# A change to a kernel

A Trainium2 kernel in Tile. Each change is traced through the code before it is run; then its result is given, and at the end why.

## The inputs

From the reference program:

~~~python
D_MODEL = 1024
BATCH = 1
SEQ = 1024
DEPTH = 1
CTX_LEN = 256
GRID_W = 64
RET_HEADS = 4
RET_DK = 128
RET_DV = 128
RET_QK = RET_HEADS * RET_DK
RET_V = RET_HEADS * RET_DV
DIFF_HEADS = 4
DIFF_HD = 64
DIFF_DV = 2 * DIFF_HD
DIFF_QK = DIFF_HEADS * 2 * DIFF_HD
DIFF_V = DIFF_HEADS * DIFF_DV
MIX_WIDTH = RET_V + DIFF_V
IN_COLS = 2 * RET_QK + 2 * RET_V + 2 * DIFF_QK + DIFF_V
D_FF = 2816
CONV_WIDTH = 3
CHUNK = 128
Q_BLOCK = 128
ROPE_BASE = 10000.0
EPS = 1e-6
GN_EPS = 1e-5
N_MOD = 6
kernel_name = "hybrid_retention_diffattn_dit_layer"
_drawn_inputs = setup_inputs
def setup_inputs(seed: int = 0) -> dict:
    key = jax.random.key(seed)
    ks = jax.random.split(key, 20)
    f32 = jnp.float32
    D = D_MODEL
    a = 5.0 + jnp.arange(RET_HEADS, dtype=f32)
    base_logit = jnp.log(2.0 ** a - 1.0)
    return {
        "x": jax.random.normal(ks[0], (BATCH, SEQ, D), f32),
        "c": jax.random.normal(ks[1], (BATCH, D), f32),
        "ctx": jax.random.normal(ks[2], (BATCH, CTX_LEN, D), f32),
        "c_ctx": jax.random.normal(ks[3], (D,), f32),
        "w_mod": jax.random.normal(ks[4], (DEPTH, D, N_MOD * D), f32) * (0.5 * D ** -0.5),
        "b_mod": jax.random.normal(ks[5], (DEPTH, N_MOD * D), f32) * 0.02,
        "norm1_g": 1.0 + 0.02 * jax.random.normal(ks[6], (DEPTH, D), f32),
        "w_in": jax.random.normal(ks[7], (DEPTH, D, IN_COLS), f32) * D ** -0.5,
        "ret_decay_logit": base_logit[None, None, :] + 0.1 * jax.random.normal(ks[8], (DEPTH, 2, RET_HEADS), f32),
        "ret_gn_g": 1.0 + 0.02 * jax.random.normal(ks[9], (DEPTH, 2, RET_V), f32),
        "diff_lambda": 0.1 * jax.random.normal(ks[10], (DEPTH, 4, DIFF_HD), f32),
        "diff_subln_g": 1.0 + 0.02 * jax.random.normal(ks[11], (DEPTH, DIFF_V), f32),
        "w_out": jax.random.normal(ks[12], (DEPTH, MIX_WIDTH, D), f32) * MIX_WIDTH ** -0.5,
        "norm2_g": 1.0 + 0.02 * jax.random.normal(ks[13], (DEPTH, D), f32),
        "w_up": jax.random.normal(ks[14], (DEPTH, D, 2 * D_FF), f32) * D ** -0.5,
        "conv_w": jax.random.normal(ks[15], (DEPTH, CONV_WIDTH, 2 * D_FF), f32) * CONV_WIDTH ** -0.5,
        "conv_b": 0.02 * jax.random.normal(ks[16], (DEPTH, 2 * D_FF), f32),
        "w_down": jax.random.normal(ks[17], (DEPTH, D_FF, D), f32) * D_FF ** -0.5,
        "final_g": 1.0 + 0.02 * jax.random.normal(ks[18], (D,), f32),
    }
def setup_inputs(seed=0):
    import zlib
    import numpy as np
    out = dict(_drawn_inputs(seed))
    spreads = {}
    factors = {'norm1_g': 6.214,
     'ret_gn_g': 8.0,
     'diff_lambda': 5.072,
     'diff_subln_g': 8.0,
     'norm2_g': 8.0,
     'conv_b': 8.0,
     'final_g': 2.903}
    for name, (base, spread) in spreads.items():
        noise = np.random.default_rng([zlib.crc32(name.encode()), seed]).standard_normal(out[name].shape)
        drawn = base * np.exp(spread * noise) if base else spread * noise
        out[name] = __import__('jax').numpy.asarray(drawn.astype(out[name].dtype))
    for name, factor in factors.items():
        out[name] = (out[name] * factor).astype(out[name].dtype)
    return out
~~~

## The kernel

This version passes the check below. Parts that the changes do not touch are left out, as marked.

~~~python
import itertools
from contextlib import ExitStack, nullcontext
import concourse.bass as bass
import concourse.tile as tile
from concourse import mybir
from concourse._compat import with_exitstack
F32 = mybir.dt.float32
F32R = mybir.dt.float32r
BF16 = mybir.dt.bfloat16
AF = mybir.ActivationFunctionType
ALU = mybir.AluOpType
AX = mybir.AxisListType
PSUM = bass.MemoryType.PSUM
DRAM = bass.MemoryType.DRAM
P = 128
D = 1024
KD = D // P
L = 1024
NT = L // P
LC = 256
NTC = LC // P
LK = LC + L
NKT = LK // P
H = 4
DFF = 2816
NF = DFF // P
EPS = 1e-6
GN_EPS = 1e-5
LAMBDA_INIT = 0.2
RET_SCALE = 128.0 ** -0.5
DIFF_SCALE = 64.0 ** -0.5
COL_C = 0
COL_BMOD = 16
COL_N1 = 64
COL_N2 = 72
COL_SUB = 80
COL_CW = 84
COL_CB = COL_CW + 132
NCOLS = COL_CB + 44
SQP = float(P) ** 0.5
K_ID = 0
K_REL = K_ID + P
K_Q = K_REL + 2 * H * P
K_M = K_Q + 2 * H * P
K_K = K_M + 2 * P
NCONST = K_K + 2 * H
R_BMOD = 0
R_GN = 6144
R_FG = R_GN + 1024
R_DEC = R_FG + 1024
# ... lines 51 to 57 stand in the diff
OPS = dict(S="scores", M="least", E="exp", R="ratio", C="combine", T="turn", K="turned", V="values", O="out", Q="square", f="rstd", n="norm", Y="final", h="high", l="low")
TAU = dict(S0=0.6383, M0=1.1607, E0=1.3358, S1=0.0000, M1=0.2496, E1=0.5394, R=1.5264, C=1.9075, T0=2.7282, K0=2.9894, T1=2.0034, K1=2.3845, T2=2.5020, K2=2.8031, V0=3.2166, V1=3.3979, V2=3.4379, O=3.5960, Q=3.7453, f=4.1465, n=4.3243, Y=4.9985, h=5.1177, l=5.1770)
FORCE = (mybir.EngineType.PE, mybir.EngineType.DVE, mybir.EngineType.Activation, mybir.EngineType.SP)
def r32(ap):
    return ap.bitcast(F32)
@with_exitstack
def kernel_body(
    ctx: ExitStack,
    tc: tile.TileContext,
    x: bass.AP,
    ctxt: bass.AP,
    cols: bass.AP,
    rows: bass.AP,
    consts: bass.AP,
    rope: bass.AP,
    w_mod: bass.AP,
    w_mod2: bass.AP,
    w_in: bass.AP,
    w_out: bass.AP,
    w_up: bass.AP,
    w_down: bass.AP,
    out: bass.AP,
):
    nc = tc.nc
    mm = nc.tensor.matmul
    kp = ctx.enter_context(tc.tile_pool(name="kp", bufs=1))
    edge = ctx.enter_context(tc.tile_pool(name="edge", bufs=1, side="right"))
    dr = ctx.enter_context(tc.tile_pool(name="dr", bufs=1, space=DRAM))
    cl = kp.tile([P, NCOLS], F32, name="cl")
    nc.sync.dma_start(out=cl, in_=cols)
    def pad(pool, n):
        nc.vector.memset(pool.tile([P, n // 4], F32, name="pad", bufs=1), 0.0)
    pad(kp, 96)
    pad(edge, 224)
    ident = kp.tile([P, P], F32, name="ident")
    nc.sync.dma_start(out=ident, in_=consts[:, K_ID : K_ID + P])
    mhalf = kp.tile([P, 32], F32, name="mhalf")
    nc.vector.memset(mhalf, -0.5)
    ones = kp.tile([P, P], F32, name="ones")
    nc.vector.memset(ones, 1.0)
    def rsqrt(out_ap, in_ap, mul, eps, n):
        nc.vector.tensor_scalar(out=out_ap, in0=in_ap, scalar1=mul, scalar2=eps, op0=ALU.mult, op1=ALU.add)
        return nc.gpsimd.tensor_tensor(out=out_ap, in0=out_ap, in1=mhalf[:, :n], op=ALU.pow).ins
    def in_order(start, engines=FORCE, end=None):
        last = {}
        for ins in nc.cur_bb.bb.instructions[start:end]:
            if ins.engine not in engines:
                continue
            if ins.engine in last:
                tc.add_manual_dep(ins, last[ins.engine].name, mybir.DependencyInfo(mybir.DependencyClass.NoSync, mybir.DependencyReason.DATA), reason="order")
            last[ins.engine] = ins
    def passes(ps, lt, rt, first, last, more=False):
        lh, ll = lt
        rh, rl = rt
# ... lines 112 to 114 left out
    rqk_d = [dr.tile([P, NT, 4, P], F32, name=f"rqk{h}") for h in range(H)]
# ... lines 116 to 122 left out
    x1_d = [dr.tile([P, D], F32, name=f"x1d{t}") for t in range(NT)]
# ... lines 124 to 126 left out
    yr_d = [dr.tile([P, H, 2, 512], F32, name="yrd0"), dr.tile([P, H, 512], F32, name="yrd1")]
    t1_d = [dr.tile([P, 512], F32, name=f"t1d{c}") for c in range(4)]
# ... lines 129 to 134 left out
    with ExitStack() as p1:
# ... lines 136 to 138 left out
        raws = ExitStack()
        xr = raws.enter_context(tc.tile_pool(name="xr", bufs=1, side="right"))
# ... lines 141 to 169 left out
        def split_slice(raw, whi, wlo):
            nc.scalar.copy(whi, raw)
            nc.vector.tensor_tensor(out=wlo, in0=raw, in1=r32(whi), op=ALU.subtract)
        def stream_parts(b):
            sl = []
            def load():
                kk = len(sl)
                sl.append(slice_load(w_in[b][:, 2 * kk : 2 * kk + 2, :]))
                return sl[-1]
            def get(k, c0, c1):
                return tuple(t[:, k % 2, c0:c1] for t in sl[k // 2][1:])
            return get, load
        def stream_block(b):
            get, load = stream_parts(b)
            for _ in range(KD // 2):
                split_slice(*load())
            return get
# ... lines 187 to 207 left out
        def load_step(n):
            h, t = divmod(n, NT)
# ... lines 210 to 214 left out
        class Step:
            def __init__(self, n):
                self.h, self.t = divmod(n, NT)
                for m in range(n if n == 0 else n + 3, min(n + 4, H * NT)):
# ... lines 219 to 257 left out
            def gate(self):
# ... lines 259 to 262 left out
                self.pool_ins = nc.gpsimd.tensor_tensor(out=self.y, in0=self.y, in1=self.sg, op=ALU.mult).ins
            def turn(self):
# ... lines 265 to 268 left out
                if self.t >= 4:
# ... lines 270 to 272 left out
                    if c == P:
                        nc.sync.dma_start(out=yr_d[1][:, self.h, o : o + 2 * P], in_=steps["out"][:, 0, :])
# ... lines 275 to 279 left out
                nc.vector.tensor_tensor(out=lo, in0=pt, in1=r32(hi), op=ALU.subtract)
                if c == P:
                    nc.sync.dma_start(out=yr_d[0][:, self.h, :, o : o + 2 * P], in_=r32(steps["out"]))
# ... lines 283 to 294 left out
        def states_after(seq, waiting, ask):
            kv = ahead = prev = Sb = None
            for h, c in seq + [(None, None)]:
# ... lines 298 to 302 left out
                    ahead = h, c, kv[:, 0, c % 2, :], kv[:, 1, c % 2, :]
                if cur is not None:
                    hc, cc, kk, v = cur
                    pu = pst.tile([P, P], F32, name="pub", tag="tr")
                    mm(pu, kk, v, start=True, stop=True)
                    if cc == 1:
                        prev = None
                        Sb = sb.tile([P, NT, P], F32, name="Sb") if hc < H - 1 else rt.tile([P, NT, P], F32, name="Sb", bufs=1)
                        Sbs.append(Sb)
                    dst = rt.tile([P, P], F32, name="S0", tag="Sf") if cc == 1 else Sb[:, NT - 1 if cc == 0 else cc - 3, :]
                    state_step(dst, prev, pu, hc, 1)
                    prev = dst
                if c is not None:
                    yield
        def context_keys(h):
            steps["ctx"] = load_kvg(h, 0, "c", ROW_V, 2, 1)
        def outputs():
            n_steps = H * NT
            for n in range(-2, n_steps + 4):
                new = 0 <= n + 1 < n_steps
                if new:
                    steps[n + 1] = Step(n + 1)
                    steps[n + 1].score()
                if 0 <= n - 3 < n_steps:
                    steps[n - 3].turn()
                yield
                if 0 <= n < n_steps:
                    steps[n].output()
                yield
                if 0 <= n < n_steps and n % NT < NT - 1:
                    steps[n].update(steps[n + 1])
                if new and (n + 1) % NT == 0:
                    steps[n + 1].first_state()
                if 0 <= n + 2 < n_steps and (n + 2) % NT == 0:
                    context_keys((n + 2) // NT)
                if 0 <= n - 1 < n_steps:
                    steps[n - 1].gate()
                yield
        side = {"g": iter(()), "rate": 0.0, "due": 0.0}
        along = {"g": iter(()), "rate": 0.0, "due": 0.0}
        def tick():
            for one in (side, along):
                one["due"] += one["rate"]
                while one["due"] >= 1.0:
                    one["due"] -= 1.0
                    next(one["g"], None)
        def beside(g, rate, due=0.0):
            for _ in side["g"]:
                pass
            side.update(g=g, rate=rate, due=due)
        def weight_blocks():
            shared = rp.tile([P, 2, 2, 512], F32, name="g1", tag="rtab")
            g1 = shared[:, 0]
            nc.sync.dma_start(out=g1.rearrange("p n e -> p (n e)"), in_=g1_d)
# ... lines 357 to 388 stand in the diff
                for k in range(KD):
                    passes(pt, lhs(t, k), wget(k, 0, 512), k == 0, k == KD - 1)
                    tick()
                finish(t, pt)
        def store_to(dst, func=AF.Copy, scale=1.0, c0=0, center=False):
            def fin(t, pt):
                st = ev.tile([P, 4, P], F32, name="st", bufs=3)
                nc.scalar.activation(st.rearrange("p h e -> p (h e)"), pt, func, scale=scale)
                if center:
                    mu = ev.tile([P, 32], F32, name="mu")[:, 0:4]
                    nc.vector.tensor_reduce(out=mu, in_=st, axis=AX.X, op=ALU.add)
                    nc.vector.tensor_scalar(out=mu, in0=mu, scalar1=1.0 / P, scalar2=None, op0=ALU.mult)
                    nc.vector.tensor_tensor(out=st, in0=st, in1=mu.unsqueeze(2).to_broadcast([P, 4, P]), op=ALU.subtract)
                nc.sync.dma_start(out=dst(c0 + t), in_=st)
            return fin
        def context_decayed(t, pt):
            for d, row in enumerate((ROW_KF[1], ROW_KB)):
                st = ev.tile([P, 4, P], F32, name="st", bufs=3)
                nc.vector.scalar_tensor_tensor(out=st, in0=pt.rearrange("p (h e) -> p h e", e=P), scalar=RET_SCALE, in1=kd[:, :, d].unsqueeze(2).to_broadcast([P, H, P]), op0=ALU.mult, op1=ALU.mult)
                nc.sync.dma_start(out=kvg_d[0][:, :, row, t, :], in_=st)
        def decayed(xa, h, hf):
            o = er.tile([P, 4, 2, P], F32, name="xq", tag="xhl")
            for d in range(2):
                nc.gpsimd.tensor_tensor(out=o[:, :, d], in0=xa.rearrange("p (t l) -> p t l", l=P), in1=qd[:, h, d].unsqueeze(1).to_broadcast([P, 4, P]), op=ALU.mult)
            nc.sync.dma_start(out=rqk_d[h][:, 4 * hf : 4 * hf + 4, 2:4], in_=o)
        def split_store(src, dst):
            n = src.shape[-1]
            hl = er.tile([P, 2, 512], F32R, name="xhl")
            nc.scalar.copy(hl[:, 0, :n], src)
            nc.vector.tensor_tensor(out=hl[:, 1, :n], in0=src, in1=r32(hl[:, 0, :n]), op=ALU.subtract)
            newest["sp"] = nc.sync.dma_start(out=dst.rearrange("m p a l -> (m p) a l"), in_=r32(hl[:, :, :n])).ins
        def rotated(pt, dst, rtab, blk, scale, col0, h, hf):
            xa = er.tile([P, 512], F32, name="xa")
            xb = er.tile([P, 512], F32, name="xb")
            for q in range(P // blk):
                o = (q ^ 1) * blk
                nc.scalar.activation(xb[q * blk : (q + 1) * blk, :], pt[o : o + blk, :], AF.Copy, scale=scale)
            cs = rtab[:, 0, hf * 512 : (hf + 1) * 512]
            sn = rtab[:, 1, hf * 512 : (hf + 1) * 512]
            nc.vector.scalar_tensor_tensor(out=xa, in0=pt, scalar=scale, in1=cs, op0=ALU.mult, op1=ALU.mult)
            nc.vector.tensor_tensor(out=xb, in0=xb, in1=sn, op=ALU.mult)
            newest["dve"] = nc.vector.tensor_tensor(out=xa, in0=xa, in1=xb, op=ALU.add).ins
            c0 = col0 + hf * 512
            if blk == 32:
                split_store(xa, dst[h][:, :, :, c0 : c0 + 512])
            else:
                newest["sp"] = nc.sync.dma_start(out=dst[h][:, 4 * hf : 4 * hf + 4, :], in_=xa.rearrange("p (t l) -> p t l", l=P)).ins
            return xa
        def natural_copy(xa, h, hf):
            pk = pst.tile([P, 4, P], F32, name="pk", tag="tr")
            for i in range(4):
                nc.tensor.transpose(pk[:, i, :], xa[:, i * P : (i + 1) * P], ident)
            for d, row in enumerate((ROW_KF[0], ROW_KB)):
                st = ev.tile([P, 4, P], F32, name="st", bufs=3)
# ... lines 443 to 445 left out
        def transposed(wget, dst, rtab, blk, scale, col0, order, nat=False, also=None):
            todo = []
            for h, hf in order:
# ... lines 449 to 454 left out
                xa = rotated(pt, dst, rtab, blk, scale, col0, h, hf)
                if also:
                    also(xa, h, hf)
                if nat:
                    todo.append((xa, h, hf))
# ... lines 460 to 462 left out
        def after(engine):
            return tc.issue_after(newest[engine]) if engine in newest else nullcontext()
        def modulations():
# ... lines 466 to 474 left out
            for n in range(n_steps):
# ... lines 476 to 484 left out
                for _ in range(MOD_TICKS):
                    if done is not None and k > 0:
                        next(done, None)
                    yield
                if k == KD - 1:
                    done = modulated2(i)
            for _ in range(MOD_TICKS):
                yield
            yield from done
        def modulated2(i):
            acc = maccs.pop(i)
            if i in (0, 3):
                dst = g1_d if i == 0 else g2_d
                for n in range(2):
# ... lines 499 to 503 left out
                    yield
            else:
                pg = pst.tile([P, KD, 2], F32, name="pg2", tag="tr")
                for d in range(KD):
                    mm(pg[:, d, :], acc[:, d * P : (d + 1) * P], ones[:, 0:2], start=True, stop=True)
                    yield
# ... lines 510 to 516 left out
        with ExitStack() as p0:
# ... lines 518 to 558 left out
            def modulate(tiles, d, who, hi, lo):
# ... lines 560 to 569 left out
                eng.tensor_tensor(out=lo, in0=tmp[:, :n], in1=r32(hi), op=ALU.subtract)
# ... lines 571 to 574 left out
            wget, load = stream_parts(2)
# ... lines 576 to 589 left out
            def feature_low(d):
                nc.vector.tensor_tensor(out=hT[1][0][:, d, :], in0=xraw[:, d, :], in1=r32(hT[0][0][:, d, :]), op=ALU.subtract)
# ... lines 592 to 595 left out
            def second_half():
                rows = [xs[t] for t in range(4, 8)]
                for d in range(KD):
                    modulate(rows, d, 0, hT[0][1][:, d, :], hT[1][1][:, d, :])
                    yield
# ... lines 601 to 604 left out
            def context_rows():
                raws.close()
                cp = pctx.enter_context(tc.tile_pool(name="cp", bufs=1, side="right", reuse_waits="tile"))
                cT.extend(cp.tile([P, KD, LC], F32R, name=f"cT{a}") for a in range(2))
                for t, xt in enumerate(xc):
                    normalize(xt, t)
                    yield
                for d in range(KD):
                    modulate(xc, d, 1, cT[0][:, d, :], cT[1][:, d, :])
                    yield
# ... lines 615 to 619 left out
            raw, whi, wlo = load()
# ... lines 621 to 652 left out
            nc.vector.tensor_tensor(out=wlo[:, 0, :], in0=raw[:, 0, :], in1=r32(whi[:, 0, :]), op=ALU.subtract)
# ... lines 654 to 659 left out
            nc.vector.tensor_tensor(out=wlo[:, 1, :], in0=raw[:, 1, :], in1=r32(whi[:, 1, :]), op=ALU.subtract)
            in_order(start)
            slices = {1: load()}
# ... lines 663 to 667 left out
            for d in range(KD):
                sq = squared.get(d, (None,) * 3)
                if d < KD - 1:
# ... lines 671 to 673 left out
                    if d in (0, 2):
                        slices[2 + d // 2] = load()
# ... lines 676 to 684 left out
                if d < KD - 1:
# ... lines 686 to 690 left out
                    for t in {2: (4, 5), 3: (6,)}.get(d, ()):
# ... lines 692 to 699 left out
                    for t in {2: (4, 5), 3: (6, 7)}.get(d, ()):
# ... lines 701 to 710 left out
            natural(wget, lat_lhs, range(4, NT), keep_rv)
            beside(iter(()), 0.0)
            natural(wget, ctx_lhs, range(NTC), store_to(kvg_row(ROW_V), center=True))
        er = p1.enter_context(tc.tile_pool(name="er", bufs=2, reuse_waits="tile"))
# ... lines 715 to 739 left out
        with tc.tile_pool(name="rc0", bufs=1) as r0:
# ... lines 741 to 753 left out
            nc.vector.tensor_scalar(out=nlam, in0=ls[:, 1:2], scalar1=ls[:, 0:1], scalar2=LAMBDA_INIT, op0=ALU.subtract, op1=ALU.subtract)
# ... lines 755 to 799 left out
        along.update(g=weight_blocks(), rate=PREP_RATE, due=PREP_DUE)
        natural(wg, lat_lhs, range(NT), store_to(kvg_row(ROW_G), func=AF.Silu, c0=NTC))
        wg = stream_block(6)
        beside(outputs(), 1.05, -12.0)
        natural(wg, lat_lhs, range(NT), store_to(dv_row, c0=NTC))
        for _ in along["g"]:
            pass
        with tc.issue_after(steps[8].pool_ins):
# ... lines 808 to 816 left out
        def loads(name, bufs=1, **kw):
            return aload.enter_context(tc.tile_pool(name=name, bufs=bufs, side="right", reuse_waits="tile", **kw))
# ... lines 819 to 823 left out
        n_units = NT * H
        units = {}
        class Unit:
            def __init__(self, i):
                self.i = i
                self.h, self.qt = divmod(i, NT)
# ... lines 830 to 841 left out
            def exp(self, m):
                self.p[m] = al.tile([P, LK], F32, name=f"p{m}")
                self.exp_ins = nc.scalar.activation(self.p[m], self.pa[m][:, :LK], AF.Exp, scale=-1.0, bias=self.mt[:, m : m + 1], accum_out=self.s[:, m : m + 1]).ins
# ... lines 845 to 873 left out
            def rstd(self):
                nc.vector.scalar_tensor_tensor(out=self.ss, in0=self.e, scalar=EPS * P, in1=self.ss, op0=ALU.mult, op1=ALU.add)
                self.pool_ins = nc.gpsimd.tensor_tensor(out=self.ss, in0=self.ss, in1=mhalf[:, :1], op=ALU.pow)
            def norm(self):
                nc.scalar.activation(self.o, self.o, AF.Copy, scale=self.ss)
            def final(self):
                self.y = yraw("y12" if self.qt < 4 else "y22", self.h)[:, self.qt % 4 * P : (self.qt % 4 + 1) * P]
# ... lines 881 to 884 left out
            def low(self):
                if self.qt == 3:
                    opb[self.h] = op_tile("b", self.h)
                    nc.scalar.copy(opb[self.h][:, 0, :], yraw("y12", self.h))
                    later.append(dict(out=opb[self.h][:, 1, :], in0=yraw("y12", self.h), in1=r32(opb[self.h][:, 0, :]), op=ALU.subtract))
                if self.qt == 7:
                    s2, y22, y12 = (yraw(n, self.h) for n in ("s2", "y22", "y12"))
                    later.append(dict(out=s2, in0=y22, in1=yraw("s3", self.h), op=ALU.subtract))
                    later.append(dict(out=y12, in0=y12, in1=s2, op=ALU.subtract))
# ... lines 894 to 897 left out
        def load(i):
            h, qt = divmod(i, NT)
            ms = ((1, 2), (0, 1)) if i == 0 else ((0, 2),)
            behind = iter(FIRST_LOADS if i == 0 else ())
            def spaced():
                n = next(behind, None)
                return nullcontext() if n is None else tc.issue_after(steps[n].pool_ins)
            if qt == 0:
                cur["k"] = ak[h % 2].tile([P, 2, LK], F32R, name="ks")
            if qt % 4 == 0:
                cur["q"] = (aq0, aq1)[qt // 4].tile([P, 2, 2, 4 * P], F32R, name="qhl")
            if qt % 4 == 0:
                for a in range(2):
                    with spaced():
                        nc.gpsimd.dma_start(out=cur["q"][a * 64 : (a + 1) * 64], in_=dq_d[h].rearrange("m p a l -> p a m l")[:, :, :, qt * P : (qt + 4) * P])
            if qt == 0:
                for m0, m1 in ms:
                    for a in range(2):
                        with spaced():
                            nc.gpsimd.dma_start(out=cur["k"][a * 64 : (a + 1) * 64, m0:m1], in_=dk_d[h].rearrange("m p a l -> p a m l")[:, a, m0:m1])
            if qt == 0:
                cur["v"] = av.tile([P, NKT, P], F32, name="va")
                nc.gpsimd.dma_start(out=cur["v"], in_=dv_d[:, h * P : (h + 1) * P].rearrange("(c p) e -> p c e", p=P))
            return dict(cur)
        warm = al.tile([P, 64], F32, name="warm", bufs=1)
        nc.scalar.activation(warm[:, 0:1], nlam, AF.Exp)
        fore = [load(i) for i in range(3)]
        for i in range(3):
            units[i] = Unit(i)
            vars(units[i]).update(fore[i])
        def begin(i, *todo):
            for op in todo:
                units[i].run(op)
                begun.add((i, op))
        class LastQueries:
            def __init__(self, h, hf):
                self.h, self.hf = h, hf
                self.pt = ps_a.tile([P, 512], F32, name="pl", tag="mm")
                self.xa = er.tile([P, 512], F32, name="xa")
                self.xb = er.tile([P, 512], F32, name="xb")
# ... lines 938 to 942 left out
            def swapped(self):
                for q in range(4):
                    nc.scalar.activation(self.xb[q * 32 : (q + 1) * 32, :], self.pt[(q ^ 1) * 32 : ((q ^ 1) + 1) * 32, :], AF.Copy, scale=-DIFF_SCALE)
            def cosine(self):
                nc.vector.scalar_tensor_tensor(out=self.xa, in0=self.pt, scalar=-DIFF_SCALE, in1=self.cs, op0=ALU.mult, op1=ALU.mult)
            def sine(self):
                nc.vector.tensor_tensor(out=self.xb, in0=self.xb, in1=self.sn, op=ALU.mult)
                nc.vector.tensor_tensor(out=self.xa, in0=self.xa, in1=self.xb, op=ALU.add)
            def high(self):
                self.hl = er.tile([P, 2, 512], F32R, name="xhl")
                nc.scalar.copy(self.hl[:, 0, :], self.xa)
            def low(self):
                nc.vector.tensor_tensor(out=self.hl[:, 1, :], in0=self.xa, in1=r32(self.hl[:, 0, :]), op=ALU.subtract)
            def store(self):
                c0 = self.hf * 512
                nc.sync.dma_start(out=dq_d[self.h][:, :, :, c0 : c0 + 512].rearrange("m p a l -> (m p) a l"), in_=r32(self.hl))
            def copied(self):
                nc.scalar.activation(self.xa, self.pt, AF.Copy, scale=-DIFF_SCALE)
            def rotated_on_gpsimd(self):
                for q in range(4):
                    nc.sync.dma_start(out=self.xb[q * 32 : (q + 1) * 32, :], in_=self.xa[(q ^ 1) * 32 : ((q ^ 1) + 1) * 32, :])
                self.hl = er.tile([P, 2, 512], F32R, name="xhl")
                done = []
                for o, a, b, op in (
                    (self.xa, self.xa, self.cs, ALU.mult),
                    (self.xb, self.xb, self.sn, ALU.mult),
                    (self.hl[:, 0, :], self.xa, self.xb, ALU.add),
                    (self.xa, self.xa, self.xb, ALU.add),
                    (self.hl[:, 1, :], self.xa, r32(self.hl[:, 0, :]), ALU.subtract),
                ):
                    done.append(nc.gpsimd.tensor_tensor(out=o, in0=a, in1=b, op=op).ins)
                return done[3]
        begun = set()
        start = len(nc.cur_bb.bb.instructions)
        qa, qb = [LastQueries(*by_head[i]) for i in (-2, -1)]
        begin(0, "S1", "M1", "E1")
        qa.products(0, 4)
        begin(0, "S0", "M0")
        qa.products(4, KD)
        begin(0, "E0")
        qa.cosine()
        qa.swapped()
        begin(0, "R", "C")
        qb.products(0, 2)
        begin(1, "S1", "M1")
        qa.sine()
        begin(1, "E1")
        qa.high()
        qb.products(2, 4)
        begin(1, "S0", "M0")
        qa.low()
        qa.store()
        begin(1, "E0")
        qb.products(4, 6)
        begin(2, "S1", "M1")
        qb.products(6, KD)
        qb.copied()
        begin(2, "E1", "S0")
        in_order(start, FORCE[:3])
        last_sum = qb.rotated_on_gpsimd()
        qb.store()
        psl.close()
    ctx_y = ctx.enter_context(ExitStack())
    opp = ctx_y.enter_context(tc.tile_pool(name="opp", bufs=1, reuse_waits="tile"))
    wrS = ExitStack()
    wrp = wrS.enter_context(tc.tile_pool(name="wrp", bufs=7, reuse_waits="tile"))
    def op_tile(tag, k, name=None):
        return opp.tile([P, 2, 512], F32R, name=name or f"op{tag}{k}", tag=f"{tag}{k}")
    def op_tiles(tag, name):
        return [op_tile(tag, k, f"{name}{k}") for k in range(4)]
    PLACES = dict(s2=0, s3=2, y12=4, y22=6)
    raw_tiles = {}
    def yraw(n, k):
        key = n, k // 2
        if key not in raw_tiles:
            raw_tiles[key] = opp.tile([P, 2, 512], F32, name=f"{n}{k // 2}", tag=f"r{PLACES[n] + k // 2}")
        return raw_tiles[key][:, k % 2, :]
    opb, later = {}, []
    u_ops, v_ops, a_ops = {}, {}, {}
    def first_weights():
        srcs = [(u_ops, "u", c, w13_d[c][:, 0, :]) for c in range(4)] + [(v_ops, "v", c, w2_d[c][:, 0, :]) for c in range(4)]
        raws = []
        for i in range(len(srcs) + 3):
            k = i // 2
# ... lines 1027 to 1038 stand in the diff
                    part = r32(a_ops[k - 2][:, a, :])
                    later.append(dict(out=s3, in0=(part, s3)[a], in1=(s3, part)[a], op=(ALU.subtract, ALU.add)[a]))
            if i >= 3:
                ops, tag, c, _ = srcs[i - 3]
                o = ops[c] = op_tile(tag, c)
                nc.scalar.copy(o[:, 0, :], raws[i - 3])
                later.append(dict(out=o[:, 1, :], in0=raws[i - 3], in1=r32(o[:, 0, :]), op=ALU.subtract))
            yield
    def next_op():
        if later:
            nc.gpsimd.tensor_tensor(**later.pop(0))
    prep = first_weights()
    with ExitStack() as p2:
        gap = p2.enter_context(tc.tile_pool(name="gap", bufs=1, reuse_waits="tile")).tile([P, GAP], F32, name="gap")
        at = p2.enter_context(tc.tile_pool(name="at", bufs=2, reuse_waits="tile"))
        psa = p2.enter_context(tc.tile_pool(name="psa", bufs=1, space=PSUM, reuse_waits="tile"))
        start = len(nc.cur_bb.bb.instructions)
        order = sorted(TAU.items(), key=lambda it: it[1] % 1.0)
        for n in range(n_units + 8):
            if 2 < n < n_units:
                units[n] = Unit(n)
                vars(units[n]).update(fore[n])
            for op, t in order:
                u = n - int(t)
                if 0 <= u < n_units and (u, op) not in begun:
                    units[u].run(op)
                if op == "f" and 8 <= n < n_units + 4:
                    next(prep, None)
                    with tc.issue_after(units[u].pool_ins.ins):
                        for _ in range(1 + (n > 18)):
                            next_op()
            if n == 5:
                first_aT.close()
                ak.append(loads("ak1"))
            if n + 3 < n_units:
                with tc.issue_after(units[n - 5].pool_ins.ins) if n >= 5 else nullcontext():
                    fore.append(load(n + 3))
        in_order(start)
        tc.add_manual_dep(last_sum, units[0].pool_ins.ins.name, mybir.DependencyInfo(mybir.DependencyClass.NoSync, mybir.DependencyReason.DATA), reason="order")
    while later:
        next_op()
    aload.close()
    wrS.close()
    ctx_r = ctx.enter_context(ExitStack())
    wst = ctx_r.enter_context(tc.tile_pool(name="wst", bufs=2, side="right"))
    wop = ctx_r.enter_context(tc.tile_pool(name="wop", bufs=6, side="right"))
    def split_op(src):
        hi = wop.tile([P, 4, P], F32R, name="whi")
        lo = wop.tile([P, 4, P], F32R, name="wlo")
        nc.scalar.copy(hi, src)
        nc.vector.tensor_tensor(out=lo, in0=src, in1=r32(hi), op=ALU.subtract)
        return hi, lo
    def raw_load(name, src, pool=None):
        o = (pool or wst).tile([P, KD, P], F32, name=name)
# ... lines 1093 to 1105 left out
    x1 = [(x1lp if t < 4 else x1hp).tile([P, D], F32, name=f"x1_{t}") for t in range(NT)]
    raw0 = rwp.tile([P, KD, 512], F32, name="raw0")
    sm2 = rwp.tile([P, 64], F32, name="sm2")
    def x1_load(ts):
        for t in ts:
            nc.sync.dma_start(out=x1[t], in_=x[t * P : (t + 1) * P, :])
# ... lines 1112 to 1124 left out
        else:
            nc.vector.tensor_scalar(out=raw, in0=pt, scalar1=m2[:, 1, d : d + 1], scalar2=m2[:, 0, d : d + 1], op0=ALU.mult, op1=ALU.add)
    def split_to(src, tt, c):
        nc.scalar.copy(tt[c][:, 0, :], src)
        nc.vector.tensor_tensor(out=tt[c][:, 1, :], in0=src, in1=r32(tt[c][:, 0, :]), op=ALU.subtract)
    def turned0():
        for d in range(KD):
            turned(0, d, raw0[:, d, :], d % 2 == 0)
            split_to(raw0[:, d, :], (B11, B21)[d // 4], d % 4)
            yield
    NPRE = 3
    NSUM = 2
    def up_load(j):
        return raw_load("wra", w_up[j]), raw_load("wrb", w_up[j + NF], third_b if j == NSUM else None)
    def sums_in_place(a, b):
        a1, a2, b1, b2 = a[:, 0:4, :], a[:, 4:8, :], b[:, 0:4, :], b[:, 4:8, :]
        nc.gpsimd.tensor_tensor(out=b1, in0=b1, in1=b2, op=ALU.add)
        nc.gpsimd.tensor_tensor(out=a1, in0=b1, in1=a1, op=ALU.subtract)
        nc.gpsimd.tensor_tensor(out=a2, in0=a2, in1=a1, op=ALU.subtract)
    C = 512
    left, right = slice(0, C), slice(C, D)
    with ExitStack() as p3:
        psr = p3.enter_context(tc.tile_pool(name="psr", bufs=1, space=PSUM, side="right", reuse_waits="tile"))
        pso = p3.enter_context(tc.tile_pool(name="pso", bufs=1, space=PSUM, reuse_waits="tile"))
        def others(name):
            return [(psr if r < 2 else pso).tile([P, C], F32, name=f"{name}{r}", tag=f"o{r}") for r in range(4)]
        def out_product(ps, r, y, w, first):
            rs = slice(r * P, (r + 1) * P)
            for k in range(4):
                passes(ps, (y[k][:, 0, rs], y[k][:, 1, rs]), (w[k][:, 0, :], w[k][:, 1, :]), first and k == 0, k == 3, not first)
                tick()
        def to_x1(t, cols, ps):
            nc.vector.tensor_tensor(out=x1[t][:, cols], in0=ps, in1=x1[t][:, cols], op=ALU.add)
        def split_into(o, src):
            nc.scalar.copy(o[:, 0, :], src)
            nc.vector.tensor_tensor(out=o[:, 1, :], in0=src, in1=r32(o[:, 0, :]), op=ALU.subtract)
        def c_ops(n):
            o = [wst.tile([P, 2, C], F32R, name=n, tag=("wra", "wrb")[k % 2]) for k in range(4)]
            for k in range(4):
                split_into(o[k], yraw(n, k))
            return o
        def raw_sums(n, tag):
            o = [wop.tile([P, C], F32, name=n, tag=tag) for _ in range(4)]
            for k in range(4):
                nc.sync.dma_start(out=o[k], in_=dict(t1=t1_d[k], t3=w13_d[k][:, 1, :], w21=w2_d[k][:, 0, :], w22=w2_d[k][:, 1, :])[n])
            return o
        def split_all(tag, name, srcs):
            o = op_tiles(tag, name)
            for k in range(4):
                split_into(o[k], srcs[k])
            return o
        for r in range(2):
            psr.tile([P, C], F32, name="spare", tag=f"o{r}")
        w22raw, t1raw = raw_sums("w22", "whi"), raw_sums("t1", "wlo")
# ... lines 1179 to 1185 stand in the diff
            out_product(chain[r], r, a_ops, u_ops, True)
            to_x1(r, left, chain[r])
# ... lines 1188 to 1202 stand in the diff
            to_x1(r, left, other[r])
        t1o = split_all("v", "t1o", t1raw)
        s1o = split_all("a", "s1o", [yraw("s2", k) for k in range(4)])
        for r in range(4):
            out_product(chain[r], r, s2o, t2o, False)
            to_x1(r, right, chain[r])
        t3raw = raw_sums("t3", "wlo")
        s4o = split_all("b", "s4o", [yraw("y12", k) for k in range(4)])
        other = others("of")
        for r in range(4):
            out_product(other[r], r, s1o, t1o, True)
            to_x1(4 + r, right, other[r])
        s3o = c_ops("s3")
        t3o = split_all("u", "t3o", t3raw)
        for r in range(4):
            out_product(other[r], r, s4o, w22o, False)
            to_x1(r, right, other[r])
            norm2(r)
        y22o = split_all("a", "y22o", [yraw("y22", k) for k in range(4)])
        t4o = split_all("v", "t4o", w21raw)
        B11 = [op_tile("r", k, f"B11{k}") for k in range(4)]
        B21 = [op_tile("r", 4 + k, f"B21{k}") for k in range(4)]
        turn_tile = [lambda c=itertools.cycle(range(2)): psr.tile([P, 512], F32, name="pt3", tag=f"o{next(c)}")]
        beside(turned0(), 0.5, -3.0)
        for r in range(4):
            out_product(chain[r], r, s3o, t3o, False)
            to_x1(4 + r, right, chain[r])
        pre = [raw_load("wra" if j < 2 else "wrb", w_up[j]) for j in range(NPRE)]
        early = [[split_op(a[:, c : c + 4, :]) for c in (0, 4)] for a in pre]
        raws = [up_load(j) for j in range(NSUM)]
        sums_in_place(*raws[0])
        for r in (3, 0, 1, 2):
            out_product(chain[r], r, y22o, t4o, False)
            to_x1(4 + r, left, chain[r])
            scaled = norm2(4 + r)
        with tc.issue_after(scaled):
            sums_in_place(*raws[1])
        beside(iter(()), 0.0)
    x1lS.close()
    ctx_t = ctx.enter_context(ExitStack())
    cmb = ctx_t.enter_context(tc.tile_pool(name="cmb", bufs=1, reuse_waits="tile"))
    psA = ctx_r.enter_context(tc.tile_pool(name="psA", bufs=4, space=PSUM, reuse_waits="tile"))
    psB = ctx_r.enter_context(tc.tile_pool(name="psB", bufs=2, space=PSUM, reuse_waits="tile"))
    pstS = ExitStack()
    pst = pstS.enter_context(tc.tile_pool(name="pst3", bufs=2, space=PSUM, side="right", reuse_waits="tile"))
    turn_tile[0] = lambda: pst.tile([P, 512], F32, name="pt3", tag="tr")
    T1, B22, T3, T4 = (op_tiles(tag, n) for tag, n in (("b", "T1"), ("a", "B22"), ("w", "T3"), ("v", "T4")))
    T2 = []
    tmpS = ExitStack()
    tmpT = tmpS.enter_context(tc.tile_pool(name="tmpT", bufs=1, side="right"))
    def turned1():
        def less(o, a, b):
            nc.vector.tensor_tensor(out=o, in0=a, in1=b, op=ALU.subtract)
        r12 = [t[:, c, :] for t in [opp.tile([P, 2, 512], F32, name=f"r12{i}", tag=f"u{i}") for i in range(2)] for c in range(2)]
        for c in range(4):
# ... lines 1258 to 1260 left out
            yield
        for c in range(4):
# ... lines 1263 to 1268 left out
            yield
        T2.extend(op_tiles("u", "T2"))
        for c in range(4):
            split_to(raw0[:, c, :], T2, c)
            yield
    def last_blocks():
        for c in range(4):
            b11, b21 = raw0[:, c, :], raw0[:, c + 4, :]
            nc.vector.tensor_tensor(out=b21, in0=b21, in1=b11, op=ALU.subtract)
# ... lines 1278 to 1285 left out
    def combined(j):
        a, b = raws.pop(0)
        a1, a2, b1, b2 = a[:, 0:4, :], a[:, 4:8, :], b[:, 0:4, :], b[:, 4:8, :]
        if j < NSUM:
            s3 = cmb.tile([P, 4, P], F32, name="cmb", bufs=3)
            nc.gpsimd.tensor_tensor(out=s3, in0=b2, in1=a1, op=ALU.subtract)
            return dict(p3=a2, p4=b2, p5=b1, p6=a1, p7=s3)
        s1, s2, s3 = [cmb.tile([P, 4, P], F32, name="cmb", bufs=3) for _ in range(3)]
        nc.gpsimd.tensor_tensor(out=s1, in0=b1, in1=b2, op=ALU.add)
        nc.gpsimd.tensor_tensor(out=s2, in0=s1, in1=a1, op=ALU.subtract)
        nc.gpsimd.tensor_tensor(out=s3, in0=a1, in1=b1, op=ALU.subtract)
        nc.gpsimd.tensor_tensor(out=b1, in0=a2, in1=s2, op=ALU.subtract)
        return dict(p1=a1, p2=a2, p3=b1, p4=b2, p5=s1, p6=s2, p7=s3)
# ... lines 1299 to 1326 left out
    with ExitStack() as p4:
# ... lines 1328 to 1339 left out
        raws.append(up_load(NSUM))
        held = {}
        def down_operands(j, g):
# ... lines 1343 to 1346 left out
            if not odd:
                s34 = up.tile([P, 2, 512], F32, name="s34", bufs=1)
                nc.vector.tensor_tensor(out=s34[:, 0, :], in0=lo, in1=hi, op=ALU.subtract)
# ... lines 1350 to 1354 left out
            nc.vector.tensor_tensor(out=s21[:, 0, :], in0=s21[:, 1, :], in1=held["lo"], op=ALU.subtract)
            eng.dma_start(out=a_d[1][m], in_=s21)
            nc.vector.tensor_tensor(out=held["s34"][:, 1, :], in0=lo, in1=s21[:, 0, :], op=ALU.subtract)
            eng.dma_start(out=a_d[2][m], in_=held["s34"])
        class Block:
# ... lines 1360 to 1385 left out
            def sixth_out(self):
                return nc.scalar.copy(self.ua[:, 512:], self.chain).ins
# ... lines 1388 to 1404 left out
            def middle(self, other):
                self.sixth()
                copied = self.sixth_out()
                if self.j == 3:
                    with tc.issue_after(copied):
                        other.left_middle()
                    other.left_sides()
                with tc.issue_after(copied) if self.j < 6 else nullcontext():
# ... lines 1413 to 1440 left out
        raws.append(up_load(NSUM + 1))
# ... lines 1442 to 1489 left out
        for j in range(3, NF):
            if j + 1 < NF:
                raws.append(up_load(j + 1))
# ... lines 1493 to 1526 left out
    with ExitStack() as p5:
# ... lines 1528 to 1531 left out
        def a_pair(i, m, n=2, alone=False):
# ... lines 1533 to 1540 left out
            nc.vector.tensor_tensor(out=o[:, 1, : n * C], in0=raw, in1=r32(o[:, 0, : n * C]), op=ALU.subtract)
            return [tuple(o[:, a, c * C : (c + 1) * C] for a in range(2)) for c in range(n)]
        def less(o, a, b):
            nc.vector.tensor_tensor(out=o, in0=a, in1=b, op=ALU.subtract)
# ... lines 1545 to 1548 left out
        W = {}
# ... lines 1550 to 1562 left out
        acc = [fin.tile([P, D], F32, name=f"acc{t}") for t in range(NT)]
# ... lines 1564 to 1568 left out
        sm4 = fin.tile([P, NT, 2], F32, name="sm4")
# ... lines 1570 to 1581 left out
        def gated(t, c, src=None, xt=None):
            if xt is None:
                xt = x1_half(t, c)
            dst = acc[t][:, halves[c]]
            nc.vector.tensor_tensor(out=dst, in0=dst if src is None else src, in1=g2bc[:, halves[c]], op=ALU.mult)
            nc.vector.tensor_tensor(out=dst, in0=dst, in1=xt, op=ALU.add)
# ... lines 1588 to 1603 left out
        for m in range(M):
            s2, s1 = a_pair(1, m)
            t1 = split1(W[m, 0, 0])
            less(W[m, 0, 0], W[m, 1, 1], W[m, 0, 0])
            step(c1, s2, split1(W[m, 0, 0]), False, m == M - 1, True)
            step(c2, s1, t1, m == 0, m == M - 1)
# ... lines 1610 to 1612 left out
            if 2 <= m < 6:
                gated(m - 2, 0)
# ... lines 1615 to 1618 left out
        for m in range(M):
            s3, s4 = a_pair(2, m)
            less(W[m, 0, 1], W[m, 1, 1], W[m, 0, 1])
            step(c1, s3, split1(W[m, 0, 1]), False, m == M - 1, True)
# ... lines 1623 to 1625 left out
            less(lo, W[m, 1, 0], r32(hi))
            T4s.append((hi, lo))
            if 0 < m <= NT:
                gated((m + 3) % NT, 1)
# ... lines 1630 to 1667 left out
        for t in range(4):
            for i, ops in enumerate(late_ops):
                step(c1, *ops, False, i == 3, True, [t])
            gated(4 + t, 0, c1[t], x1s[t])
# ... lines 1672 to 1700 left out
def lay_out(inputs):
# ... lines 1702 to 1716 left out
    arrays = {
# ... lines 1718 to 1726 left out
        "w_out": kmajor(a["w_out"][0], 2),
# ... lines 1728 to 1742 left out
~~~

## The check

Each version is built for the chip and then run in the instruction-level simulator with its race detector on. The run must end, and the outputs must be finite and agree with the reference within bounds. A version can fail by a data race, a semaphore race, a deadlock, NaN or inf, wrong values, a read of memory that it has not written, or a refusal by the build. The simulator fills memory that was never written with NaN and refuses most reads of bytes that still belong to an earlier tile. Tile gives a tile its slot at its first write; tiles of one tag take their slots in the order in which the code first writes them, while other ready work may be reordered; a deadlock over slots is found when the kernel is built.

## Change 1, to the kernel above

~~~diff
--- before.py
+++ after.py
@@ -51,7 +51,7 @@
 R_LAM = R_DEC + 8
 TAIL = 2
 GAP = 128
-PREP_RATE, PREP_DUE = 0.4, -8.0
+PREP_RATE, PREP_DUE = 0.22, -1.0
 SPARE = (16, 4)
 MOD_TICKS = 7
 FIRST_LOADS = (22, 23, 25, 26, 28, 30)
@@ -357,32 +357,35 @@
             blocks = {}
             def load(c, i):
                 t = blocks[c, i] = shared[:, 1] if c % 2 > i else er.tile([P, 2, 512], F32, name=f"w{i}x", tag="xhl")
-                (nc.sync if c + i < 2 else nc.gpsimd).dma_start(out=t, in_=w_out[:, :, 4 * i + c, :].rearrange("n p e -> p n e"))
-            def gated(t):
-                nc.gpsimd.tensor_tensor(out=t, in0=t, in1=g1, op=ALU.mult)
+                nc.gpsimd.dma_start(out=t, in_=w_out[:, :, 4 * i + c, :].rearrange("n p e -> p n e"))
+            def gated(t, half):
+                nc.vector.tensor_tensor(out=t[:, half, :], in0=t[:, half, :], in1=g1[:, half, :], op=ALU.mult)
             def kept(dst, o):
                 nc.gpsimd.dma_start(out=dst, in_=o)
             load(0, 0)
             load(0, 1)
+            load(1, 0)
             for c in range(4):
-                wa, wb = blocks[c, 0], blocks[c, 1]
+                wa, wb = blocks[c, 0], blocks.get((c, 1))
+                for half in range(2):
+                    yield
+                    gated(wa, half)
+                    if c and half:
+                        load(c, 1)
+                        wb = blocks[c, 1]
                 yield
-                gated(wa)
-                if c == 0:
-                    load(1, 0)
-                yield
-                gated(wb)
+                t1 = er.tile([P, 512], F32, name="t1", tag=("xa", "xb")[c % 2])
+                nc.vector.tensor_tensor(out=t1, in0=wa[:, 1, :], in1=wa[:, 0, :], op=ALU.subtract)
+                kept(t1_d[c], t1)
+                for half in range(2):
+                    yield
+                    gated(wb, half)
                 kept(w2_d[c], wb)
                 yield
-                t1 = er.tile([P, 512], F32, name="t1", tag=("xa", "xb")[c % 2])
-                nc.gpsimd.tensor_tensor(out=t1, in0=wa[:, 1, :], in1=wa[:, 0, :], op=ALU.subtract)
-                kept(t1_d[c], t1)
-                yield
-                nc.gpsimd.tensor_tensor(out=wa[:, 1, :], in0=wb[:, 1, :], in1=wa[:, 1, :], op=ALU.subtract)
+                nc.vector.tensor_tensor(out=wa[:, 1, :], in0=wb[:, 1, :], in1=wa[:, 1, :], op=ALU.subtract)
                 kept(w13_d[c], wa)
-                for n, i in ((c + 1, 1), (c + 2, 0)):
-                    if n < 4:
-                        load(n, i)
+                if c < 2:
+                    load(c + 2, 0)
         def natural(wget, lhs, tiles, finish):
             for t in tiles:
                 pt = mm_tile("pn")
@@ -1027,12 +1030,12 @@
             if i < len(srcs):
                 if i % 4 == 0:
                     yraw("s3", k)
-                    nc.sync.dma_start(out=raw_tiles["s3", k // 2], in_=yr_d[1][:, k : k + 2])
+                    nc.gpsimd.dma_start(out=raw_tiles["s3", k // 2], in_=yr_d[1][:, k : k + 2])
                 if i % 2 == 0:
                     a_ops[k] = op_tile("a", k, "y11o")
                     nc.gpsimd.dma_start(out=a_ops[k], in_=yr_d[0][:, k])
                 raws.append(wrp.tile([P, 512], F32, name="woraw"))
-                nc.sync.dma_start(out=raws[i], in_=srcs[i][3])
+                nc.gpsimd.dma_start(out=raws[i], in_=srcs[i][3])
             if i >= 4 and i % 2 == 0:
                 s3 = yraw("s3", k - 2)
                 for a in range(2):
@@ -1179,7 +1182,7 @@
         x1_load(range(4))
         t2raw = [wop.tile([P, C], F32, name="t2", tag=("whi", "wlo")[k % 2]) for k in range(4)]
         for k in range(4):
-            nc.gpsimd.tensor_tensor(out=t2raw[k], in0=w22raw[k], in1=t1raw[k], op=ALU.subtract)
+            nc.vector.tensor_tensor(out=t2raw[k], in0=w22raw[k], in1=t1raw[k], op=ALU.subtract)
         chain = [psr.tile([P, C], F32, name=f"oc{r}", tag=f"c{r}") for r in (3, 0, 1, 2)]
         chain = chain[1:] + chain[:1]
         for r in range(4):
@@ -1188,15 +1191,13 @@
         with tc.issue_after(units[n_units - 1].exp_ins):
             s2o = c_ops("s2")
         t2o = split_all("u", "t2o", t2raw)
-        with tc.issue_after(units[n_units - 1].pool_ins.ins):
-            for k in range(4):
-                for a in range(2):
-                    nc.gpsimd.tensor_tensor(out=yraw("s2", k), in0=yraw("s2", k), in1=r32(a_ops[k][:, a, :]), op=ALU.add)
-        x1_load(range(4, NT))
+        for k in range(4):
+            for a in range(2):
+                nc.vector.tensor_tensor(out=yraw("s2", k), in0=yraw("s2", k), in1=r32(a_ops[k][:, a, :]), op=ALU.add)
         w22o = split_all("w", "w22o", w22raw)
         w21raw = raw_sums("w21", "whi")
         for k in range(4):
-            nc.gpsimd.tensor_tensor(out=w21raw[k], in0=w21raw[k], in1=t2raw[k], op=ALU.subtract)
+            nc.vector.tensor_tensor(out=w21raw[k], in0=w21raw[k], in1=t2raw[k], op=ALU.subtract)
         other = others("os")
         for r in range(4):
             out_product(other[r], r, opb, v_ops, True)
~~~

### Trace

1. The hunks, in order.
- Constants: `PREP_RATE, PREP_DUE` go from 0.4, -8.0 to 0.22, -1.0, which paces the generator `weight_blocks`.
- `weight_blocks`: all loads of `w_out` go to the GpSimd queue. `gated` works on halves on VectorE. The order of `t1`, `w2_d` and `w13_d` work changes, as do the load points. Buffers are tag "xhl" of `er` (2 slots), `shared` under "rtab", and "xa"/"xb".
- `first_weights`: the loads of `s3` and `raws[i]` move from the sync queue to the GpSimd queue.
- Phase 3, first part: the `t2raw` subtraction moves to VectorE.
- Phase 3, second part: the additions into `yraw("s2", k)` move to VectorE and lose their `issue_after`. The `w21raw` subtraction moves to VectorE. The line `x1_load(range(4, NT))` disappears, which concerns tiles `x1[4]` to `x1[7]`.

2. Pacing. Each `natural` over 8 tiles calls `tick()` 8 × 8 = 64 times, so two of them give 128. With 0.22 and -1.0 the generator is advanced 128 × 0.22 - 1 = 27.16, about 27 times. The new body yields 2 + 1 + 2 + 1 = 6 times per `c`, 24 in all, so the 25th advance ends it. Even a shortfall is covered by `for _ in along["g"]: pass`. No block is skipped.

3. Names and slots in `weight_blocks`. Is `wb` ever None when used?
- c = 0: `load(0, 0)`, `load(0, 1)` and `load(1, 0)` have run. `c % 2 > i` sends (0,0) and (0,1) to "xhl" and (1,0) to `shared[:, 1]`. `wb` is `blocks[0, 1]`.
- c = 1: `blocks.get((1, 1))` gives None, but after the second `gated(wa, half)` the line `load(c, 1)` runs and `wb = blocks[c, 1]` follows. `wb` is first used later, in `gated(wb, half)`.
- c = 2 and 3: the same, with (2,0) and (3,0) loaded by `if c < 2: load(c + 2, 0)` at the ends of c = 0 and c = 1.

The "xhl" first writes come as (0,0), (0,1), (2,0), (1,1), (2,1), (3,1). The third needs (0,0) or (0,1): the last accessor of (0,0), `kept(w13_d[0], wa)`, stands in front of it. The fourth needs the other of the two: (0,1) is last read by the subtraction and `kept(w2_d[0], wb)`, and the last accessors of both are earlier. The fifth needs (2,0) or (1,1): (1,1) is finished at the end of c = 1. The sixth needs (2,0) or (2,1), both finished at the end of c = 2. No tile waits for something coded after it, so two slots suffice.

4. Values in `weight_blocks`. The old order gated both blocks, then formed `t1` as gated wa half 1 minus gated wa half 0, then overwrote wa half 1. The new order forms `t1` after both halves of wa are gated and before `wa[:, 1, :]` is overwritten. `w2_d[c]` gets wb fully gated; `w13_d[c]` gets wa half 0 and the difference. These are the old numbers. `load(3, 0)` overwrites `shared[:, 1]` after `kept(w13_d[1], wa)` has read it, a hazard within one tile that dependency tracking orders. All operands are F32 in SBUF, legal for VectorE, with equal shapes [P, 512]. `g1` is `shared[:, 0]`, filled by the sync DMA at the top. This closes on unchanged arithmetic.

5. `first_weights`. Could a DMA on the GpSimd queue wait for a GpSimd operation behind it? `wrp` has 7 buffers and `srcs` 8 entries, so only `raws[7]` reuses a slot, that of `raws[0]`. The generator is advanced once per n from n = 8, so `raws[7]` is loaded at i = 7, n = 15. The low part of `raws[0]` enters `later` at i = 3, n = 11. At most one entry comes before then, appended by `low` of unit 3 (l = 5.1770, so n = 8, after "f" in sorted order) and popped at n = 9. So the low part is issued at n = 11, ahead of n = 15. The DMA does not wait on an operation behind it. `in_order` in this phase uses `FORCE`, which has no Pool engine, so no edge of `in_order` contradicts this.

6. The arithmetic moved to VectorE in phase 3. `t2raw[k]` reads `w22raw` and `t1raw`, both filled by `raw_sums`. `w21raw` reads `t2raw` after `t2o = split_all(...)`; the value is untouched in between. The additions into `yraw("s2", k)` come after `c_ops("s2")` has read them, a WAR on tracked tiles, and `s1o` reads them afterwards. The lost `issue_after` is an ordering preference: writers of `s2` are the GpSimd entries in `later`, drained by `while later: next_op()`, and tile tracking supplies the wait across engines. These operands carry two SBUF inputs spanning all 128 partitions from 0, so the hang over differing start quadrants described in the Trainium skill's VectorE page does not arise.

7. The removed load. Who writes `x1[4]` to `x1[7]` before their first read? The tiles are made in `x1 = [(x1lp if t < 4 else x1hp).tile(...)]`, which writes nothing. The loader is `nc.sync.dma_start(out=x1[t], in_=x[t * P : (t + 1) * P, :])` inside `x1_load(ts)`. Printed calls after the change: only `x1_load(range(4))`, trips t = 0, 1, 2, 3. The removed `x1_load(range(4, NT))` covered t = 4, 5, 6, 7, and no replacement stands in either half of the hunk.

Uses, run by hand: the first chain loop touches `to_x1(r, left, ...)` for r = 0..3, which is loaded. `other = others("of")` follows, then `to_x1(4 + r, right, other[r])` with r = 0. That expands to `nc.vector.tensor_tensor(out=x1[4][:, 512:1024], in0=ps, in1=x1[4][:, 512:1024], op=ALU.add)`. The instruction reads the tile as `in1`, and it is also the tile's first write. r = 3 does the same to `x1[7]`. Later `to_x1(4 + r, left, chain[r])` reads the other half.

Could a left-out line fill them? The body from the changed hunks up to this read is printed in full, without such a load. The definitions around lines 1112 to 1124 are not all visible, but the former code placed this load explicitly here; a second one elsewhere would have been redundant. Nothing printed fills them.

8. Consequence. The residual rows 512 to 1023 of `x` never reach SBUF. The address either was never written, or held phase-2 tiles. In both cases the first `to_x1(4 + r, right, ...)` reads bytes that this tile never received. If that read were let through, NaN or stale data would spread through `norm2(4 + r)`.

9. Weighing. The paced weight preparation, the slots and the engine moves close. The missing load of `x1[4..7]` is certain on every schedule and is met at the first add into `x1[4]`. The forecast is a read of unwritten memory, with NaN as a lesser alternative label for the same event.

Verdict before the run: it reads memory that it has not written, or goes out of bounds (chance of passing: 3 in 100).

### Result

The version read memory that it had not written, or went out of bounds.

~~~text
RuntimeError: Attempt to read data for sbuf tensor x1_4_7057 (id: 1059) accessed memory that's potentially conflicting with
  - p1_6805 (line 846, id: 1023)
~~~

## Trying a fix

Step 7 found this fault. `x1_4_7057` is `x1[4]`, whose first access is now the `in1` read in `to_x1`; `p1_6805`, made by `exp` at line 846, still owns bytes there. The repair must supply the removed load, where the passing version issued it.

~~~diff
--- before.py
+++ after.py
@@ -1195,4 +1195,5 @@
             for a in range(2):
                 nc.vector.tensor_tensor(out=yraw("s2", k), in0=yraw("s2", k), in1=r32(a_ops[k][:, a, :]), op=ALU.add)
+        x1_load(range(4, NT))
         w22o = split_all("w", "w22o", w22raw)
         w21raw = raw_sums("w21", "whi")
~~~

`x1_load(range(4, NT))` makes four DMAs the first writes of `x1[4]` to `x1[7]`, before both `to_x1(4 + r, ...)` groups, so the tiles take over their bytes and hold the rows of `x`. It adds no space and restores the old order on the sync queue. The remaining risk is a fault later in the run, or wrong values from the VectorE additions and subtractions, that the early stop hid. Their operands and order traced clean, so a pass is likely. Chance of passing: 88 in 100.

The patched version passed the check.

The pass confirms that the load in front of `w22o` supplies what the adds need; the patched version was not run on a chip. The patch cures the fault. It gives up only the change's removal of that load. The forecast says "before both `to_x1(4 + r, ...)` groups", but three are printed: `right` with `other`, `right` with `chain` and `left` with `chain`. No hunk was tested alone.

## Why change 1 failed

The rule comes from the check's terms: the simulator refuses most reads of bytes that still belong to an earlier tile. An in-place add does not fill its tile, since it reads it as `in1`. Before the change, `x1_load(range(4, NT))` stood ahead of these adds and protected them.

A chip would be harmed too (not run): the sums would start from leftover bytes, and those output rows would be wrong.

The trace in hindsight. The forecast was right, and for the right cause. Step 7 decided it and holds. Recounted: 128 × 0.22 - 1 = 27.16 advances against 24 yields, and `raws[7]` is loaded at n = 15 against the low part of `raws[0]` at n = 11.

Step 8 left open whether the bytes were never written or held a phase-2 tile; the message settles it as the latter. Its words "never reach SBUF" are too wide: what the printed code shows is that the rows never reach `x1[4]` to `x1[7]`. Step 7 rested partly on left-out definitions near `x1_load`, with the guess that a second load elsewhere would have been redundant; the message bears out that none filled the tile. The pass of the patched version supports steps 2 to 6 in the simulator only.

To carry over. When a change rewrites a block that also holds a load, match each removed load against every later read of those tiles, above all in-place adds that take the tile as an input at its first write.
